# A change to a kernel

A Trainium2 kernel in Tile for eight cores. Each change is traced through the code before it is run; then its result is given, and at the end why.

## The inputs

From the reference program:

~~~python
D_MODEL = 1024
BATCH = 1
SEQ = 1024
DEPTH = 1
N_META = 16
ROPE_THETA = 500000.0
NORM_EPS = 1e-5
DA_HEADS = 8
DA_HEAD_DIM = 64
DA_V_DIM = 2 * DA_HEAD_DIM
DA_QK_WIDTH = DA_HEADS * 2 * DA_HEAD_DIM
DA_WIDTH = DA_HEADS * DA_V_DIM
DA_ROT_DIM = DA_HEAD_DIM // 4
Q_BLOCK = 128
GLA_HEADS = 4
GLA_KEY_DIM = D_MODEL // 2
GLA_VAL_DIM = D_MODEL
GLA_DK = GLA_KEY_DIM // GLA_HEADS
GLA_DV = GLA_VAL_DIM // GLA_HEADS
GLA_GATE_RANK = 16
GLA_GATE_NORMALIZER = 16.0
GLA_CHUNK = 64
IN_SPLITS = (DA_QK_WIDTH, DA_QK_WIDTH, DA_WIDTH, DA_WIDTH,
             GLA_KEY_DIM, GLA_KEY_DIM, GLA_VAL_DIM, GLA_VAL_DIM,
             GLA_GATE_RANK,
             D_MODEL, D_MODEL)
W_IN_COLS = 4 * 1024 + 512 + 512 + 1024 + 1024 + 16 + 2 * 1024
kernel_name = "hybrid_diffattn_gla_gated_block"
_drawn_inputs = setup_float32
def setup_float32(seed: int = 0) -> dict:
    key = jax.random.key(0)
    ks = jax.random.split(key, 17)
    f32 = jnp.float32
    n = lambda k, shape, s: jax.random.normal(k, shape, f32) * s
    return {
        "x": n(ks[0], (BATCH, SEQ, D_MODEL), 1.0),
        "meta_tokens": n(ks[1], (N_META, D_MODEL), 1.0),
        "norm_w": 1.0 + n(ks[2], (DEPTH, D_MODEL), 0.02),
        "w_in": n(ks[3], (DEPTH, D_MODEL, W_IN_COLS), D_MODEL ** -0.5),
        "lam_q1": n(ks[4], (DEPTH, DA_HEAD_DIM), 0.1),
        "lam_k1": n(ks[5], (DEPTH, DA_HEAD_DIM), 0.1),
        "lam_q2": n(ks[6], (DEPTH, DA_HEAD_DIM), 0.1),
        "lam_k2": n(ks[7], (DEPTH, DA_HEAD_DIM), 0.1),
        "da_subln_w": 1.0 + n(ks[8], (DEPTH, DA_V_DIM), 0.02),
        "gla_gate_w2": n(ks[9], (DEPTH, GLA_GATE_RANK, GLA_KEY_DIM), GLA_GATE_RANK ** -0.5),
        "gla_gate_b": n(ks[10], (DEPTH, GLA_KEY_DIM), 0.01),
        "gla_norm_w": 1.0 + n(ks[11], (DEPTH, GLA_DV), 0.02),
        "w_branch_a": n(ks[12], (DEPTH, DA_WIDTH, D_MODEL), DA_WIDTH ** -0.5),
        "w_branch_b": n(ks[13], (DEPTH, GLA_VAL_DIM, D_MODEL), GLA_VAL_DIM ** -0.5),
        "w_out": n(ks[14], (DEPTH, D_MODEL, D_MODEL), D_MODEL ** -0.5),
        "final_norm_w": 1.0 + n(ks[15], (D_MODEL,), 0.02),
    }
def setup_float32(seed=0):
    import zlib
    import numpy as np
    out = dict(_drawn_inputs(seed))
    spreads = {}
    factors = {'norm_w': 3.398,
     'lam_k1': 7.521,
     'lam_q2': 8.0,
     'lam_k2': 3.013,
     'da_subln_w': 34.987,
     'gla_gate_b': 27.094,
     'gla_norm_w': 28.973,
     'final_norm_w': 8.178}
    for name, (base, spread) in spreads.items():
        noise = np.random.default_rng([zlib.crc32(name.encode()), seed]).standard_normal(out[name].shape)
        drawn = base * np.exp(spread * noise) if base else spread * noise
        out[name] = __import__('jax').numpy.asarray(drawn.astype(out[name].dtype))
    for name, factor in factors.items():
        out[name] = (out[name] * factor).astype(out[name].dtype)
    return out
def setup_inputs():
    return {k: jnp.asarray(v).astype(jnp.bfloat16) for k, v in setup_float32(0).items()}
~~~

## The kernel

This version passes the check below. Parts that the changes do not touch are left out, as marked.

~~~python
import math
import ml_dtypes
import numpy as np
import concourse.bass as bass
from concourse import mybir
from concourse.kernels.custom_comms.mesh import (
    tile_mesh_allgather_device,
    tile_mesh_alltoall_device,
)
AF = mybir.ActivationFunctionType
ALU = mybir.AluOpType
AX = mybir.AxisListType
# ... lines 13 to 17 left out
EPS = 1e-5
# ... lines 19 to 21 left out
def _tables():
    i = np.arange(128)
    ident = np.eye(128)
    rot = np.zeros((128, 128))
    for base in (0, 64):
        for r in range(8):
            rot[base + 8 + r, base + r] = -1.0
            rot[base + r, base + 8 + r] = 1.0
    causal = np.where(i[None, :] <= i[:, None], 0.0, NEG)
    base16 = ((i[:, None] // 16 == i[None, :] // 16) & (i[:, None] <= i[None, :])).astype(float)
    consts = np.concatenate([ident, rot, causal, base16], axis=1)
    half = 8
    inv = 500000.0 ** (-np.arange(half, dtype=np.float64) / half)
    pos = np.concatenate([np.arange(1024) + N_META, np.arange(N_META)])
    ang = (pos[None, :].astype(np.float32) * inv.astype(np.float32)[:, None]).astype(np.float64)
    cos = np.ones((128, 1040))
    sin = np.zeros((128, 1040))
    for base in (0, 64):
        for o in (0, 8):
            cos[base + o : base + o + 8] = np.cos(ang)
            sin[base + o : base + o + 8] = np.sin(ang)
    trig = np.concatenate([cos, sin], axis=1)
    sel = np.zeros((8, 128, 2))
    for p in range(8):
        sel[p, :, 0] = 1.0 - (p % 2)
        sel[p, :, 1] = p % 2
    mm = (i >= 112).astype(float)[:, None]
    bf = lambda a: np.ascontiguousarray(a).astype(ml_dtypes.bfloat16)
    return bf(consts), bf(trig), sel.astype(np.float32), mm.astype(np.float32)
def kernel(tc, ins, outs):
    nc = tc.nc
    PE, V, S, G, SP = nc.tensor, nc.vector, nc.scalar, nc.gpsimd, nc.sync
    x = ins["x"][0]
    w_in = ins["w_in"][0]
    out = outs[0][0]
    c_np, t_np, sel_np, mm_np = _tables()
    c_d = nc.inline_tensor(c_np, name="c_tab")
    t_d = nc.inline_tensor(t_np, name="t_tab")
    sel_d = nc.inline_tensor(sel_np, name="s_tab")
    mm_d = nc.inline_tensor(mm_np, name="m_tab")
    pid = SP.partition_id()
    gh = pid // 2
    pe_pid = PE.partition_id()
    off = PE.snap((pe_pid % 2) * 512)
    from contextlib import ExitStack
    with ExitStack() as es:
        pool = es.enter_context(tc.sbuf_pool(name="sb", bufs=1))
        work = es.enter_context(tc.sbuf_pool(name="work", bufs=2))
        p_s = es.enter_context(tc.psum_pool(name="p_s", bufs=2))
        p_m = es.enter_context(tc.psum_pool(name="p_m", bufs=3))
        p_t = es.enter_context(tc.psum_pool(name="p_t", bufs=1))
# ... lines 73 to 91 stand in the diff
        w_ak = pool.tile([128, 8, 128], BF16, name="w_ak")
# ... lines 93 to 138 stand in the diff
        nhalf = pool.tile([128, 8], F32, name="nhalf")
# ... lines 140 to 145 stand in the diff
        V.tensor_scalar(out=sw[:, 0:1], in0=sw_b[:, 0:1], scalar1=0.5 * (1.0 - LAM_INIT), scalar2=None, op0=ALU.mult)
        V.tensor_scalar(out=sw[:, 1:3], in0=sw_b[:, 1:3], scalar1=0.5, scalar2=None, op0=ALU.mult)
        lp = pool.tile([128, 2, 64], F32, name="lp")
        V.tensor_tensor(lp[:], lamv[:, 0:2, :], lamv[:, 2:4, :], ALU.mult)
        ls = pool.tile([128, 2], F32, name="ls")
        V.reduce_sum(out=ls[:], in_=lp[:], axis=AX.X)
        le = pool.tile([128, 2], F32, name="le")
        S.activation(out=le[:], in_=ls[:], func=AF.Exp)
# ... lines 154 to 268 stand in the diff
        ln_inst = S.activation(out=t_abs[:], in_=t_abs[:], func=AF.Ln, bias=1.0)
        lg = pool.tile([128, 528], F32, name="lg")
        V.tensor_scalar(out=lg[:], in0=gk_ps[:, 496:1024], scalar1=gb[:], scalar2=0.0, op0=ALU.add, op1=ALU.min)
        G.tensor_tensor(lg[:], lg[:], t_abs[:], ALU.subtract)
        ones = pool.tile([128, 528], BF16, name="ones")
# ... lines 274 to 291 stand in the diff
            E, l = [], work.tile([128, 2], F32, name="l", bufs=3)
            for m in range(2):
                q = qz[m][:, i * 128 : (i + 1) * 128]
                s_ps = p_s.tile([128, 1024], F32, name="s_ps", tag="s_ps")
                over = i == 7
                n = nr if over else nr + 16
                for c0 in range(0, n, 512):
                    c1 = min(c0 + 512, n)
                    r1 = min(c1, nr)
                    if r1 > c0:
                        PE.matmul(s_ps[:, c0:r1], lhsT=q, rhs=kT[:, c0:r1], start=True, stop=False, skip_group_check=True)
                    if c1 > nr:
                        PE.matmul(s_ps[:, nr:c1], lhsT=q, rhs=kT[:, 1024:1040], start=(r1 <= c0), stop=True, skip_group_check=True)
                PE.matmul(s_ps[:, nr - 128 : nr], lhsT=ident, rhs=causal, start=False, stop=True, skip_group_check=True)
                nm = work.tile([128, 1], F32, name="nm", bufs=4)
                V.tensor_reduce(out=nm[:], in_=s_ps[:, 0:n], axis=AX.X, op=ALU.max, negate=True)
                e = work.tile([128, 1040], BF16, name=f"E{m}")
                if over:
                    m_ps = mm_ps([128, 512])
                    PE.matmul(m_ps[:, 0:16], lhsT=q, rhs=kT[:, 1024:1040], start=True, stop=True)
                    nm2 = work.tile([128, 1], F32, name="nm2")
                    V.tensor_reduce(out=nm2[:], in_=m_ps[:, 0:16], axis=AX.X, op=ALU.max, negate=True)
                    V.tensor_tensor(nm[:], nm[:], nm2[:], ALU.min)
                    l2 = work.tile([128, 1], F32, name="l2")
                    S.activation(out=e[:, nr : nr + 16], in_=m_ps[:, 0:16], func=AF.Exp, bias=nm[:], accum_out=l2[:])
                S.activation(out=e[:, 0:n], in_=s_ps[:, 0:n], func=AF.Exp, bias=nm[:], accum_out=l[:, m : m + 1])
                if over:
                    V.tensor_tensor(l[:, m : m + 1], l[:, m : m + 1], l2[:], ALU.add)
                E.append(e)
            rl = work.tile([128, 2], F32, name="rl", bufs=3)
            V.reciprocal(rl[:], l[:])
            D = work.tile([128, 2, 128], BF16, name="D")
            V.tensor_scalar(out=D[:, 0, :], in0=ident, scalar1=rl[:, 0:1], scalar2=None, op0=ALU.mult)
            V.tensor_scalar(out=D[:, 1, :], in0=ident, scalar1=rl[:, 1:2], scalar2=neglam[:], op0=ALU.mult, op1=ALU.mult)
            blocks = [(j * 128, j) for j in range(i + 1)] + [(nr - 112, 8)]
            PT = work.tile([128, 9, 128], BF16, name="PT")
            for b0 in range(0, len(blocks), 4):
                grp = blocks[b0 : b0 + 4]
                pt_ps = p_t.tile([128, 4, 128], F32, name="pt")
                for g, (col, _) in enumerate(grp):
                    PE.matmul(pt_ps[:, g, :], lhsT=E[0][:, col : col + 128], rhs=D[:, 0, :], start=True, stop=False)
                    PE.matmul(pt_ps[:, g, :], lhsT=E[1][:, col : col + 128], rhs=D[:, 1, :], start=False, stop=True)
                evac_copy(PT[:, b0 : b0 + len(grp), :], pt_ps[:, 0 : len(grp), :])
            o_ps = mm_ps([128, 512])
            for b, (_, vb) in enumerate(blocks):
                PE.matmul(o_ps[:, 0:128], lhsT=PT[:, b, :], rhs=va[:, vb, :], start=(b == 0), stop=(b == len(blocks) - 1))
            ss = work.tile([128, 1], F32, name="ss", bufs=4)
            jk = work.tile([128, 128], BF16, name="jk")
            S.activation(out=jk[:], in_=o_ps[:, 0:128], func=AF.Square, accum_out=ss[:])
            r = rsqrt_mean(ss[:], 1.0 / 128, "r")
            th = work.tile([128, 128], BF16, name="th")
            ti = S.activation(out=th[:], in_=zs[:, i, :], func=AF.Tanh, scale=0.5)
            tanh_insts.append(ti)
            zz = work.tile([128, 128], BF16, name="zz")
            V.scalar_tensor_tensor(out=zz[:], in0=th[:], scalar=1.0, in1=zs[:, i, :], op0=ALU.add, op1=ALU.mult)
            og = work.tile([128, 128], BF16, name="og")
            V.scalar_tensor_tensor(out=og[:], in0=o_ps[:, 0:128], scalar=r[:], in1=zz[:], op0=ALU.mult, op1=ALU.mult)
# ... lines 349 to 354 stand in the diff
        blast = br[:, :, 127:128]
        gq3 = gq[:].rearrange("p (n t) -> p n t", t=128)
        gk3 = gk[:, 16:528].rearrange("p (n t) -> p n t", t=128)
        dif = pool.tile([128, 4, 128], F32, name="dif", tag="xt0")
        G.tensor_tensor(dif[:], br, bprev.to_broadcast([128, 4, 128]), ALU.subtract)
        eq = pool.tile([128, 4, 128], BF16, name="eq")
        S.activation(out=eq[:], in_=dif[:], func=AF.Exp, scale=1.0 / 16)
        Qs = pool.tile([128, 4, 128], BF16, name="Qs")
        V.tensor_tensor(Qs[:], eq[:], gq3, ALU.mult)
        dif2 = pool.tile([128, 4, 128], F32, name="dif2", tag="xt1")
        G.tensor_tensor(dif2[:], blast.to_broadcast([128, 4, 128]), br, ALU.subtract)
        ek = pool.tile([128, 4, 128], BF16, name="ek")
        S.activation(out=ek[:], in_=dif2[:], func=AF.Exp, scale=1.0 / 16)
        Ks = pool.tile([128, 5, 128], BF16, name="Ks")
        G.memset(Ks[:, 4, :], 0.0)
        V.tensor_tensor(Ks[:, 0:4, :], ek[:], gk3, ALU.mult)
        difm = pool.tile([128, 16], F32, name="difm")
        G.tensor_tensor(difm[:], bc[:, 15:16].to_broadcast([128, 16]), bm, ALU.subtract)
        ekm = pool.tile([128, 16], BF16, name="ekm")
        S.activation(out=ekm[:], in_=difm[:], func=AF.Exp, scale=1.0 / 16)
        V.tensor_tensor(Ks[:, 4, 112:128], ekm[:], gk[:, 0:16], ALU.mult)
        dcy = pool.tile([128, 4], F32, name="dcy")
        dd = pool.tile([128, 4], F32, name="dd")
        G.tensor_tensor(dd[:].unsqueeze(2), blast, bprev, ALU.subtract)
        S.activation(out=dcy[:], in_=dd[:], func=AF.Exp, scale=1.0 / 16)
        dst = pool.tile([128, 5], F32, name="dst")
        ds_ = pool.tile([128, 5], F32, name="ds_")
        G.tensor_tensor(ds_[:, 0:4].unsqueeze(2), bprev, bc[:, 15:16].unsqueeze(1).to_broadcast([128, 4, 1]), ALU.subtract)
        G.tensor_tensor(ds_[:, 4:5], bc[:, 527:528], bc[:, 15:16], ALU.subtract)
        S.activation(out=dst[:], in_=ds_[:], func=AF.Exp, scale=1.0 / 16)
        ps = mm_ps([128, 5, 128], BF16)
        for n in range(5):
            PE.transpose(ps[:, n, :], Ks[:, n, :], ident)
        K2 = pool.tile([128, 5, 128], BF16, name="K2")
        evac_copy(K2[:], ps[:])
        Sm = pool.tile([128, 256], F32, name="Sm")
        ps = mm_ps([128, 256])
        PE.matmul(ps[:], lhsT=K2[:, 4, :], rhs=vg[:, 0, :], start=True, stop=True)
        V.tensor_copy(Sm[:], ps[:])
        Sl = [None]
        for n in range(4):
            ps = mm_ps([128, 256])
            PE.matmul(ps[:], lhsT=K2[:, n, :], rhs=vg[:, n + 1, :], start=True, stop=True)
            sn = pool.tile([128, 256], F32, name=f"Sl{n + 1}")
            if n == 0:
                V.tensor_copy(sn[:], ps[:])
            else:
                V.scalar_tensor_tensor(out=sn[:], in0=Sl[n][:], scalar=dcy[:, n : n + 1], in1=ps[:], op0=ALU.mult, op1=ALU.add)
            Sl.append(sn)
        sfin = pool.tile([128, 256], BF16, name="sfin")
        V.scalar_tensor_tensor(out=sfin[:], in0=Sm[:], scalar=dst[:, 4:5], in1=Sl[4][:], op0=ALU.mult, op1=ALU.add)
        srcv = pool.tile([128, 8, 256], BF16, name="srcv")
        tile_mesh_allgather_device(tc, srcv[:], sfin[:], "R p f -> S p R f", replica_groups=GROUPS)
        v_pid = V.partition_id()
        S0 = pool.tile([128, 256], F32, name="S0")
        V.tensor_scalar(out=S0[:], in0=srcv[:, bass.ds((v_pid // 2) * 2, 1), :].squeeze(1), scalar1=sel[:, 1:2], scalar2=None, op0=ALU.mult)
        V.scalar_tensor_tensor(out=S0[:], in0=Sm[:], scalar=sel[:, 0:1], in1=S0[:], op0=ALU.mult, op1=ALU.add)
        Sn = pool.tile([128, 4, 256], BF16, name="Sn", tag="w_ak")
        V.tensor_copy(Sn[:, 0, :], S0[:])
        for n in range(1, 4):
            V.scalar_tensor_tensor(out=Sn[:, n, :], in0=S0[:], scalar=dst[:, n : n + 1], in1=Sl[n][:], op0=ALU.mult, op1=ALU.add)
        A = pool.tile([128, 4, 128], BF16, name="A")
        b16 = bc[:, 16:528].rearrange("p (m t) -> p m t", t=16)
        d16 = pool.tile([128, 32, 16], F32, name="d16", tag="xt2")
        G.tensor_tensor(d16[:], b16, b16[:, :, 7:8].to_broadcast([128, 32, 16]), ALU.subtract)
        V.tensor_scalar(out=d16[:], in0=d16[:], scalar1=640.0, scalar2=-640.0, op0=ALU.min, op1=ALU.max)
        X0 = pool.tile([128, 512], BF16, name="X0")
        X1 = pool.tile([128, 512], BF16, name="X1")
        d16f = d16[:].rearrange("p m t -> p (m t)")
        S.activation(out=X0[:], in_=d16f, func=AF.Exp, scale=1.0 / 16)
        S.activation(out=X1[:], in_=d16f, func=AF.Exp, scale=-1.0 / 16)
        V.tensor_tensor(X0[:], X0[:], gq[:], ALU.mult)
        V.tensor_tensor(X1[:], X1[:], gk[:, 16:528], ALU.mult)
        ps = mm_ps([128, 4, 128])
        for n in range(4):
            c = slice(n * 128, (n + 1) * 128)
            PE.matmul(ps[:, n, :], lhsT=X1[:, c], rhs=X0[:, c], start=True, stop=True)
        V.tensor_tensor(A[:], ps[:], base16.unsqueeze(1).to_broadcast([128, 4, 128]), ALU.mult)
        for h in (16, 32, 64):
            nb = 512 // (2 * h)
            bh = bc[:, 16:528].rearrange("p (m t) -> p m t", t=2 * h)
            ref = bh[:, :, h - 1 : h].to_broadcast([128, nb, h])
            dh = pool.tile([128, nb, 2 * h], F32, name=f"dh{h}", tag={16: "xt3", 32: "xt4", 64: "xt5"}[h])
            G.tensor_tensor(dh[:, :, 0:h], ref, bh[:, :, 0:h], ALU.subtract)
            G.tensor_tensor(dh[:, :, h:], bh[:, :, h:], ref, ALU.subtract)
            Xh = pool.tile([128, nb, 2 * h], BF16, name=f"Xh{h}")
            S.activation(out=Xh[:], in_=dh[:], func=AF.Exp, scale=1.0 / 16)
            gqh = gq[:].rearrange("p (m t) -> p m t", t=2 * h)
            gkh = gk[:, 16:528].rearrange("p (m t) -> p m t", t=2 * h)
            V.tensor_tensor(Xh[:, :, 0:h], Xh[:, :, 0:h], gkh[:, :, 0:h], ALU.mult)
            V.tensor_tensor(Xh[:, :, h:], Xh[:, :, h:], gqh[:, :, h:], ALU.mult)
            ps = mm_ps([128, 4, 64])
            per = nb // 4
            for n in range(4):
                blk = Xh[:, n * per : (n + 1) * per, :]
                PE.matmul(ps[:, n, :], lhsT=blk.rearrange("p m t -> p (m t)"), rhs=blk[:, :, h:], start=True, stop=True)
            for m in range(per):
                r = slice(2 * h * m, 2 * h * m + h)
                evac_copy(A[r, :, 2 * h * m + h : 2 * h * (m + 1)], ps[r, :, h * m : h * (m + 1)])
# ... lines 454 to 463 stand in the diff
            PE.matmul(o_ps[:], lhsT=A[:, n, :], rhs=vg[:, n + 1, :], start=True, stop=False)
            PE.matmul(o_ps[:], lhsT=Qs[:, n, :], rhs=Sn[:, n, :], start=False, stop=True)
            ss = work.tile([128, 1], F32, name="ss", bufs=4)
            jk = work.tile([128, 256], BF16, name="jkg")
            S.activation(out=jk[:], in_=o_ps[:], func=AF.Square, accum_out=ss[:])
            r = rsqrt_mean(ss[:], 1.0 / 256, "r")
            og = work.tile([128, 256], BF16, name="ogg")
            V.scalar_tensor_tensor(out=og[:], in0=o_ps[:], scalar=r[:], in1=zg[:, n, :], op0=ALU.mult, op1=ALU.mult)
            oT = mm_ps([128, 2, 128], BF16)
            for vh in range(2):
                PE.transpose(oT[:, vh, :], og[:, vh * 128 : (vh + 1) * 128], ident)
                evac_scale(obS[:, :, vh, n, :], oT[:, vh, :].rearrange("p (r j) -> p r j", r=8), sw[:, 1 + vh : 2 + vh])
        obR = pool.tile([128, 8, 128], BF16, name="obR")
# ... lines 477 to 483 stand in the diff
        V.tensor_tensor(uTo[:], ps[:], nw[:].unsqueeze(2).to_broadcast([128, 8, 128]), ALU.mult)
        gt = pool.tile([128, 16, 128], BF16, name="gt", tag="srcv")
        for g4 in range(4):
            ps = mm_ps([128, 4, 128])
            for c in range(4):
                cb = g4 * 4 + c
                for k in range(8):
                    PE.matmul(ps[:, c, :], lhsT=w_ga[g4][:, k, c * 128 : (c + 1) * 128], rhs=uTo[:, k, :], start=(k == 0), stop=(k == 7))
            tanh_insts.append(S.activation(out=gt[:, g4 * 4 : g4 * 4 + 4, :], in_=ps[:], func=AF.Tanh, scale=0.5))
        w_o = pool.tile([128, 8, 1024], BF16, name="w_o", tag="uT")
        SP.dma_start(out=w_o[:], in_=ins["w_out"][0].rearrange("(k p) c -> p k c", p=128))
        mT = pool.tile([128, 8, 128], BF16, name="mT", tag="w_aq")
        m_a = pool.tile([128, 8, 128], BF16, name="m_a", tag="xt6")
        m_b = pool.tile([128, 8, 128], BF16, name="m_b", tag="xt7")
        obRv = obR[:].rearrange("p (h s) (v t) -> p h v s t", s=2, v=2)
        for br_i, (wt, mdst) in enumerate(((w_b, m_b), (w_a, m_a))):
            for g2 in range(2):
                ps = mm_ps([128, 4, 128])
                for c in range(4):
                    cb = g2 * 4 + c
                    for k in range(8):
                        rhs = obRv[:, k // 2, k % 2, :, :] if br_i == 0 else oaR[:, k, :]
                        PE.matmul(ps[:, c, :], lhsT=wt[:, k, cb * 128 : (cb + 1) * 128], rhs=rhs, start=(k == 0), stop=(k == 7))
                g0 = (8 if br_i == 0 else 0) + g2 * 4
                V.scalar_tensor_tensor(out=mdst[:, g2 * 4 : g2 * 4 + 4, :], in0=gt[:, g0 : g0 + 4, :], scalar=1.0, in1=ps[:], op0=ALU.add, op1=ALU.mult)
                if br_i == 1:
                    V.tensor_tensor(mT[:, g2 * 4 : g2 * 4 + 4, :], m_a[:, g2 * 4 : g2 * 4 + 4, :], m_b[:, g2 * 4 : g2 * 4 + 4, :], ALU.add)
        h2 = pool.tile([128, 1024], F32, name="h2", tag="trig")
        sq = pool.tile([128, 2], F32, name="sq")
        for c in range(2):
            cs = slice(c * 512, (c + 1) * 512)
            ps = mm_ps([128, 512])
            for k in range(8):
                PE.matmul(ps[:], lhsT=mT[:, k, :], rhs=w_o[:, k, cs], start=(k == 0), stop=(k == 7))
            V.scalar_tensor_tensor(out=h2[:, cs], in0=ps[:], scalar=0.5, in1=xo[:, cs], op0=ALU.mult, op1=ALU.add)
            jk = work.tile([128, 512], BF16, name="jkf")
            S.activation(out=jk[:], in_=h2[:, cs], func=AF.Square, accum_out=sq[:, c : c + 1])
        sst = pool.tile([128, 1], F32, name="sst")
        G.tensor_tensor(sst[:], sq[:, 0:1], sq[:, 1:2], ALU.add)
        r = rsqrt_mean(sst[:], 1.0 / 1024, "r")
        res = pool.tile([128, 1024], BF16, name="res", tag="xm")
        V.scalar_tensor_tensor(out=res[:], in0=h2[:], scalar=r[:], in1=fw[:], op0=ALU.mult, op1=ALU.mult)
        fin = pool.tile([128, 8, 1024], BF16, name="fin", tag="w_b")
        tile_mesh_allgather_device(tc, fin[:], res[:], "R p f -> S p R f", replica_groups=GROUPS)
        for i in range(8):
            SP.dma_start(
                out=out[i * 128 : (i + 1) * 128, :].rearrange("(r j) d -> j r d", r=8),
                in_=fin[i * 16 : (i + 1) * 16, :, :],
            )
        for ti in tanh_insts:
            tc.add_manual_dep(
                ti.ins, ln_inst.ins.name,
# ... lines 536 to 538 left out
~~~

## The check

Each version is built for the chip and then run in the instruction-level simulator with its race detector on. The run must end, and the outputs must be finite and agree with the reference within bounds. A version can fail by a data race, a semaphore race, a deadlock, NaN or inf, wrong values, a read of memory that it has not written, or a refusal by the build. The simulator fills memory that was never written with NaN and refuses most reads of bytes that still belong to an earlier tile. Tile gives a tile its slot at its first write; tiles of one tag take their slots in the order in which the code first writes them, while other ready work may be reordered; a deadlock over slots is found when the kernel is built.

## Change 1, to the kernel above

~~~diff
--- before.py
+++ after.py
@@ -73,19 +73,14 @@
         def mm_ps(shape, dtype=F32):
             return p_m.tile(shape, dtype, name="mm", tag="mm")
         consts = pool.tile([128, 512], BF16, name="consts")
-        SP.dma_start(out=consts[:], in_=c_d[:])
+        S.dma_start(out=consts[:], in_=c_d[:])
         ident, rot = consts[:, 0:128], consts[:, 128:256]
         causal, base16 = consts[:, 256:384], consts[:, 384:512]
-        xm = pool.tile([128, 1024], BF16, name="xm")
-        V.memset(xm[:], 0.0)
-        SP.dma_start(out=xm[0:16, :], in_=ins["meta_tokens"][:, :])
-        xt = []
-        for i in range(8):
-            t = pool.tile([128, 1024], BF16, name=f"xt{i}")
-            SP.dma_start(out=t[:], in_=x[i * 128 : (i + 1) * 128, :])
-            xt.append(t)
         nw_b = pool.tile([128, 8], BF16, name="nw_b")
-        SP.dma_start(out=nw_b[:], in_=ins["norm_w"][0].rearrange("(k p) -> p k", p=128))
+        S.dma_start(out=nw_b[:], in_=ins["norm_w"][0].rearrange("(k p) -> p k", p=128))
+        xt = [pool.tile([128, 1024], BF16, name=f"xt{i}") for i in range(8)]
+        for i in range(4):
+            SP.dma_start(out=xt[i][:], in_=x[i * 128 : (i + 1) * 128, :])
         def load_cols(dst, col, width):
             SP.dma_start(out=dst, in_=w_in[:, bass.ds(col, width)].rearrange("(k p) c -> p k c", p=128))
         w_aq = pool.tile([128, 8, 128], BF16, name="w_aq")
@@ -93,46 +88,54 @@
         w_vz = pool.tile([128, 8, 256], BF16, name="w_vz")
         load_cols(w_ak[:], 1024 + pid * 128, 128)
         load_cols(w_aq[:], pid * 128, 128)
+        for i in range(4, 8):
+            SP.dma_start(out=xt[i][:], in_=x[i * 128 : (i + 1) * 128, :])
+        xm = pool.tile([128, 1024], BF16, name="xm")
+        G.memset(xm[:], 0.0)
+        SP.dma_start(out=xm[112:128, :], in_=ins["meta_tokens"][:, :])
         trig = pool.tile([128, 2080], BF16, name="trig")
         SP.dma_start(out=trig[:], in_=t_d[:])
         cos, sin = trig[:, 0:1040], trig[:, 1040:2080]
+        w_lr = pool.tile([128, 8, 128], BF16, name="w_lr")
+        G.memset(w_lr[:], 0.0)
+        SP.dma_start(out=w_lr[:, :, 0:16], in_=w_in[:, 7168:7184].rearrange("(k p) c -> p k c", p=128))
         load_cols(w_vz[:, :, 0:128], 2048 + pid * 128, 128)
         load_cols(w_vz[:, :, 128:256], 3072 + pid * 128, 128)
+        w2b = pool.tile([128, 128], BF16, name="w2b")
+        G.memset(w2b[:], 0.0)
+        SP.dma_start(out=w2b[0:16, :], in_=ins["gla_gate_w2"][0][:, bass.ds(gh * 128, 128)])
+        gb_b = pool.tile([128, 1], BF16, name="gb_b")
+        SP.dma_start(out=gb_b[:], in_=ins["gla_gate_b"][0][bass.ds(gh * 128, 128)].unsqueeze(1))
         metamask = pool.tile([128, 1], F32, name="metamask")
         SP.dma_start(out=metamask[:], in_=mm_d[:])
-        sel = pool.tile([128, 2], F32, name="sel")
-        SP.dma_start(out=sel[:], in_=sel_d[bass.ds(pid, 1)].rearrange("o p c -> (o p) c"))
         lamv = pool.tile([128, 4, 64], BF16, name="lamv")
         for n, nm in enumerate(("lam_q1", "lam_q2", "lam_k1", "lam_k2")):
             SP.dma_start(out=lamv[:, n, :], in_=ins[nm][0].partition_broadcast(128))
-        w_gq = pool.tile([128, 8, 128], BF16, name="w_gq")
-        w_gk = pool.tile([128, 8, 128], BF16, name="w_gk")
-        w_g = pool.tile([128, 8, 528], BF16, name="w_g")
-        load_cols(w_g[:, :, 0:256], 5120 + gh * 256, 256)
-        SP.dma_start(out=w_g[:, :, 256:272], in_=w_in[:, 7168:7184].rearrange("(k p) c -> p k c", p=128))
-        load_cols(w_gk[:], 4608 + gh * 128, 128)
-        load_cols(w_gq[:], 4096 + gh * 128, 128)
-        load_cols(w_g[:, :, 272:528], 6144 + gh * 256, 256)
-        w2b = pool.tile([128, 128], BF16, name="w2b")
-        V.memset(w2b[:], 0.0)
-        SP.dma_start(out=w2b[0:16, :], in_=ins["gla_gate_w2"][0][:, bass.ds(gh * 128, 128)])
-        gb_b = pool.tile([128, 1], BF16, name="gb_b")
-        SP.dma_start(out=gb_b[:], in_=ins["gla_gate_b"][0][bass.ds(gh * 128, 128)].unsqueeze(1))
         sw_b = pool.tile([128, 3], BF16, name="sw_b")
         SP.dma_start(out=sw_b[:, 0:1], in_=ins["da_subln_w"][0].unsqueeze(1))
         SP.dma_start(out=sw_b[:, 1:3], in_=ins["gla_norm_w"][0].rearrange("(k p) -> p k", p=128))
+        w_gq = pool.tile([128, 8, 128], BF16, name="w_gq")
+        w_gk = pool.tile([128, 8, 128], BF16, name="w_gk")
+        w_g = pool.tile([128, 8, 512], BF16, name="w_g")
+        load_cols(w_gk[:], 4608 + gh * 128, 128)
+        load_cols(w_g[:, :, 0:256], 5120 + gh * 256, 256)
+        load_cols(w_gq[:], 4096 + gh * 128, 128)
+        load_cols(w_g[:, :, 256:512], 6144 + gh * 256, 256)
+        sel = pool.tile([128, 2], F32, name="sel")
+        SP.dma_start(out=sel[:], in_=sel_d[bass.ds(pid, 1)].rearrange("o p c -> (o p) c"))
         xo = pool.tile([128, 1024], BF16, name="xo")
         for i in range(8):
             SP.dma_start(out=xo[i * 16 : (i + 1) * 16, :], in_=x[bass.ds(pid * 16 + i * 128, 16), :])
+        w_a = pool.tile([128, 8, 1024], BF16, name="w_a")
+        w_b = pool.tile([128, 8, 1024], BF16, name="w_b")
         w_ga = []
         for g in range(4):
             t = pool.tile([128, 8, 512], BF16, name=f"w_ga{g}", tag="w_ga", bufs=2)
             SP.dma_start(out=t[:], in_=w_in[:, 7184 + 512 * g : 7184 + 512 * (g + 1)].rearrange("(k p) c -> p k c", p=128))
             w_ga.append(t)
-        w_a = pool.tile([128, 8, 1024], BF16, name="w_a")
-        w_b = pool.tile([128, 8, 1024], BF16, name="w_b")
-        SP.dma_start(out=w_b[:], in_=ins["w_branch_b"][0].rearrange("(k p) c -> p k c", p=128))
-        SP.dma_start(out=w_a[:], in_=ins["w_branch_a"][0].rearrange("(k p) c -> p k c", p=128))
+            if g == 1:
+                SP.dma_start(out=w_b[:], in_=ins["w_branch_b"][0].rearrange("(k p) c -> p k c", p=128))
+                SP.dma_start(out=w_a[:], in_=ins["w_branch_a"][0].rearrange("(k p) c -> p k c", p=128))
         fw = pool.tile([128, 1024], BF16, name="fw")
         SP.dma_start(out=fw[:], in_=ins["final_norm_w"][:].partition_broadcast(128))
         S.preload_act_table_set("natural_log_exp_and_others")
@@ -140,6 +143,96 @@
         G.memset(nhalf[:], -0.5)
         nw = pool.tile([128, 8], F32, name="nw")
         V.tensor_copy(nw[:], nw_b[:])
+        identf = pool.tile([128, 128], F32, name="identf")
+        V.tensor_copy(identf[:], ident)
+        def rsqrt_mean(ss, inv_n, name):
+            a = work.tile([128, 1], F32, name="rs_a", bufs=4)
+            r = work.tile([128, 1], F32, name="rs_r", bufs=4)
+            G.tensor_scalar(out=a[:], in0=ss, scalar1=inv_n, scalar2=EPS, op0=ALU.mult, op1=ALU.add)
+            G.tensor_tensor(r[:], a[:], nhalf[:, 0:1], ALU.pow)
+            return r
+        uT = pool.tile([128, 8, 1040], BF16, name="uT")
+        uTo = pool.tile([128, 8, 128], BF16, name="uTo")
+        ssx = pool.tile([128, 9], F32, name="ssx")
+        rst = pool.tile([128, 9], F32, name="rst")
+        Rb = pool.tile([128, 1040], F32, name="Rb")
+        def sumsq(src, dst, on_act):
+            if on_act:
+                junk = work.tile([128, 1024], BF16, name="junk", bufs=1)
+                S.activation(out=junk[:], in_=src, func=AF.Square, accum_out=dst)
+            else:
+                junk2 = work.tile([128, 1024], BF16, name="junk2", bufs=1)
+                V.scalar_tensor_tensor(out=junk2[:], in0=src, scalar=1.0, in1=src, op0=ALU.mult, op1=ALU.mult, accum_out=dst)
+        def row_scale(c0, c1):
+            a = work.tile([128, 4], F32, name="rsx_a")
+            G.tensor_scalar(out=a[:, 0 : c1 - c0], in0=ssx[:, c0:c1], scalar1=1.0 / 1024, scalar2=EPS, op0=ALU.mult, op1=ALU.add)
+            G.tensor_tensor(rst[:, c0:c1], a[:, 0 : c1 - c0], nhalf[:, 0 : c1 - c0], ALU.pow)
+            rp = mm_ps([128, 512])
+            for c in range(c0, c1):
+                PE.transpose(rp[:, (c - c0) * 128 : (c - c0 + 1) * 128], rst[:, c : c + 1].to_broadcast([128, 128]), identf[:])
+            if c0 < 8:
+                S.copy(out=Rb[:, c0 * 128 : c1 * 128], in_=rp[:])
+            else:
+                S.copy(out=Rb[:, 1024:1040], in_=rp[:, 112:128])
+        flip = [0]
+        def evac_scale(dst, src, scale):
+            flip[0] ^= 1
+            if flip[0]:
+                V.tensor_scalar(out=dst, in0=src, scalar1=scale, scalar2=None, op0=ALU.mult)
+            else:
+                S.activation(out=dst, in_=src, func=AF.Copy, scale=scale)
+        def evac_copy(dst, src):
+            flip[0] ^= 1
+            if flip[0]:
+                V.tensor_copy(dst, src)
+            else:
+                S.copy(out=dst, in_=src)
+        def make_uT(hf):
+            for k in range(8):
+                ps = mm_ps([128, 512], BF16)
+                for i in range(4):
+                    PE.transpose(ps[:, i * 128 : (i + 1) * 128], xt[4 * hf + i][:, k * 128 : (k + 1) * 128], ident)
+                evac_scale(uT[:, k, hf * 512 : (hf + 1) * 512], ps[:], nw[:, k : k + 1])
+            for i in range(4):
+                c = 4 * hf + i
+                sumsq(xt[c][:], ssx[:, c : c + 1], i % 2 == 0)
+            row_scale(4 * hf, 4 * hf + 4)
+        kT = pool.tile([128, 1040], BF16, name="kT")
+        qz = [pool.tile([128, 1024], BF16, name=f"qz{m}") for m in range(2)]
+        G.memset(qz[0][:], 0.0)
+        G.memset(qz[1][:], 0.0)
+        def proj_rope(w, c0, n, scale, is_q):
+            ps = mm_ps([128, 512])
+            for k in range(8):
+                PE.matmul(ps[:, 0:n], lhsT=w[:, k, :], rhs=uT[:, k, c0 : c0 + n], start=(k == 0), stop=(k == 7))
+            raw = work.tile([128, 512], BF16, name="raw")
+            V.scalar_tensor_tensor(out=raw[:, 0:n], in0=ps[:, 0:n], scalar=scale, in1=Rb[:, c0 : c0 + n], op0=ALU.mult, op1=ALU.mult)
+            ps2 = mm_ps([128, 512])
+            PE.matmul(ps2[:, 0:n], lhsT=rot, rhs=raw[:, 0:n], start=True, stop=True)
+            a = work.tile([128, 512], BF16, name="rope_a")
+            G.tensor_tensor(a[:, 0:n], raw[:, 0:n], cos[:, c0 : c0 + n], ALU.mult)
+            b = work.tile([128, 512], BF16, name="rope_b")
+            V.tensor_tensor(b[:, 0:n], ps2[:, 0:n], sin[:, c0 : c0 + n], ALU.mult)
+            if is_q:
+                for m in range(2):
+                    r = slice(64 * m, 64 * m + 64)
+                    V.tensor_tensor(qz[m][r, c0 : c0 + n], a[r, 0:n], b[r, 0:n], ALU.add)
+            else:
+                V.tensor_tensor(kT[:, c0 : c0 + n], a[:, 0:n], b[:, 0:n], ALU.add)
+        for hf in range(2):
+            make_uT(hf)
+            if hf == 1:
+                ps = mm_ps([128, 8, 128], BF16)
+                for k in range(8):
+                    PE.transpose(ps[:, k, :], xm[:, k * 128 : (k + 1) * 128], ident)
+                V.tensor_tensor(uT[:, :, 1024:1040], ps[:, :, 112:128], nw[:].unsqueeze(2).to_broadcast([128, 8, 16]), ALU.mult)
+                sumsq(xm[:], ssx[:, 8:9], True)
+                row_scale(8, 9)
+            proj_rope(w_ak, hf * 512, 512, 1.0, False)
+            proj_rope(w_aq, hf * 512, 512, 0.125, True)
+        proj_rope(w_ak, 1024, 16, 1.0, False)
+        rmeta = pool.tile([128, 1], F32, name="rmeta")
+        G.tensor_tensor(rmeta[:], rst[:, 8:9], metamask[:], ALU.mult)
         gb = pool.tile([128, 1], F32, name="gb")
         V.tensor_copy(gb[:], gb_b[:])
         sw = pool.tile([128, 3], F32, name="sw")
@@ -154,115 +247,25 @@
         neglam = pool.tile([128, 1], F32, name="neglam")
         V.tensor_tensor(neglam[:], le[:, 1:2], le[:, 0:1], ALU.subtract)
         V.tensor_scalar(out=neglam[:], in0=neglam[:], scalar1=-LAM_INIT, scalar2=None, op0=ALU.add)
-        def rsqrt_mean(ss, inv_n, name):
-            a = work.tile([128, 1], F32, name="rs_a", bufs=4)
-            r = work.tile([128, 1], F32, name="rs_r", bufs=4)
-            G.tensor_scalar(out=a[:], in0=ss, scalar1=inv_n, scalar2=EPS, op0=ALU.mult, op1=ALU.add)
-            G.tensor_tensor(r[:], a[:], nhalf[:, 0:1], ALU.pow)
-            return r
-        uT = pool.tile([128, 8, 1040], BF16, name="uT")
-        uTo = pool.tile([128, 8, 128], BF16, name="uTo")
-        def normed(src, on_act, in_place=True):
-            ss = work.tile([128, 1], F32, name="ss", bufs=4)
-            if on_act:
-                junk = work.tile([128, 1024], BF16, name="junk", bufs=1)
-                S.activation(out=junk[:], in_=src[:], func=AF.Square, accum_out=ss[:])
-            else:
-                junk2 = work.tile([128, 1024], BF16, name="junk2", bufs=1)
-                V.scalar_tensor_tensor(out=junk2[:], in0=src[:], scalar=1.0, in1=src[:], op0=ALU.mult, op1=ALU.mult, accum_out=ss[:])
-            r = rsqrt_mean(ss[:], 1.0 / 1024, "r")
-            xs = src if in_place else work.tile([128, 1024], BF16, name="xs", bufs=1)
-            V.tensor_scalar(out=xs[:], in0=src[:], scalar1=r[:], scalar2=None, op0=ALU.mult)
-            return xs
-        flip = [0]
-        def evac_scale(dst, src, scale):
-            flip[0] ^= 1
-            if flip[0]:
-                V.tensor_scalar(out=dst, in0=src, scalar1=scale, scalar2=None, op0=ALU.mult)
-            else:
-                S.activation(out=dst, in_=src, func=AF.Copy, scale=scale)
-        def evac_copy(dst, src):
-            flip[0] ^= 1
-            if flip[0]:
-                V.tensor_copy(dst, src)
-            else:
-                S.copy(out=dst, in_=src)
-        for hf in range(2):
-            xs = [normed(xt[4 * hf + i], i % 2 == 0) for i in range(4)]
-            for k in range(8):
-                ps = mm_ps([128, 512], BF16)
-                for i in range(4):
-                    PE.transpose(ps[:, i * 128 : (i + 1) * 128], xs[i][:, k * 128 : (k + 1) * 128], ident)
-                evac_scale(uT[:, k, hf * 512 : (hf + 1) * 512], ps[:], nw[:, k : k + 1])
-        xs_m = normed(xm, True)
-        ps = mm_ps([128, 8, 16], BF16)
+        voff = V.snap((V.partition_id() % 2) * 512)
+        vcol = V.snap((V.partition_id() % 2) * 4)
+        Rg = pool.tile([128, 528], F32, name="Rg")
+        V.tensor_copy(Rg[:, 0:16], Rb[:, 1024:1040])
+        V.tensor_copy(Rg[:, 16:528], Rb[:, bass.ds(voff, 512)])
+        rg = pool.tile([128, 4], F32, name="rg")
+        V.tensor_copy(rg[:], rst[:, bass.ds(vcol, 4)])
+        rgh = pool.tile([128, 4], F32, name="rgh")
+        V.tensor_scalar(out=rgh[:], in0=rg[:], scalar1=0.5, scalar2=None, op0=ALU.mult)
+        lrT = pool.tile([128, 528], BF16, name="lrT")
+        ps = p_s.tile([128, 1024], F32, name="s_ps", tag="s_ps")
         for k in range(8):
-            PE.transpose(ps[:, k, :], xs_m[:, k * 128 : (k + 1) * 128], ident[:, 0:16])
-        V.tensor_tensor(uT[:, :, 1024:1040], ps[:], nw[:].unsqueeze(2).to_broadcast([128, 8, 16]), ALU.mult)
-        kT = pool.tile([128, 1040], BF16, name="kT")
-        qz = [pool.tile([128, 1024], BF16, name=f"qz{m}") for m in range(2)]
-        G.memset(qz[0][:], 0.0)
-        G.memset(qz[1][:], 0.0)
-        def proj_rope(w, c0, n, scale, is_q):
-            ps = mm_ps([128, 512])
-            for k in range(8):
-                PE.matmul(ps[:, 0:n], lhsT=w[:, k, :], rhs=uT[:, k, c0 : c0 + n], start=(k == 0), stop=(k == 7))
-            raw = work.tile([128, 512], BF16, name="raw")
-            S.activation(out=raw[:, 0:n], in_=ps[:, 0:n], func=AF.Copy, scale=scale)
-            ps2 = mm_ps([128, 512])
-            PE.matmul(ps2[:, 0:n], lhsT=rot, rhs=raw[:, 0:n], start=True, stop=True)
-            a = work.tile([128, 512], BF16, name="rope_a")
-            G.tensor_tensor(a[:, 0:n], raw[:, 0:n], cos[:, c0 : c0 + n], ALU.mult)
-            b = work.tile([128, 512], BF16, name="rope_b")
-            V.tensor_tensor(b[:, 0:n], ps2[:, 0:n], sin[:, c0 : c0 + n], ALU.mult)
-            if is_q:
-                for m in range(2):
-                    r = slice(64 * m, 64 * m + 64)
-                    V.tensor_tensor(qz[m][r, c0 : c0 + n], a[r, 0:n], b[r, 0:n], ALU.add)
-            else:
-                V.tensor_tensor(kT[:, c0 : c0 + n], a[:, 0:n], b[:, 0:n], ALU.add)
-        proj_rope(w_ak, 1024, 16, 1.0, False)
-        for hf in range(2):
-            proj_rope(w_ak, hf * 512, 512, 1.0, False)
-            proj_rope(w_aq, hf * 512, 512, 0.125, True)
-        va = pool.tile([128, 9, 128], BF16, name="va")
-        zs = pool.tile([128, 8, 128], BF16, name="zs")
-        ps = mm_ps([128, 512])
+            PE.matmul(ps[:, 496:512], lhsT=w_lr[:, k, :], rhs=uT[:, k, 1024:1040], start=(k == 0), stop=(k == 7))
         for k in range(8):
-            PE.matmul(ps[:, 0:128], lhsT=uT[:, k, 912:1040], rhs=w_vz[:, k, 0:128], start=(k == 0), stop=(k == 7))
-        V.tensor_scalar(out=va[:, 8, :], in0=ps[:, 0:128], scalar1=metamask[:], scalar2=None, op0=ALU.mult)
-        tanh_insts = []
-        for i in range(8):
-            ps = mm_ps([128, 512])
-            for k in range(8):
-                PE.matmul(ps[:, 0:256], lhsT=uT[:, k, i * 128 : (i + 1) * 128], rhs=w_vz[:, k, :], start=(k == 0), stop=(k == 7))
-            V.tensor_copy(va[:, i, :], ps[:, 0:128])
-            S.copy(out=zs[:, i, :], in_=ps[:, 128:256])
-        gq = pool.tile([128, 512], BF16, name="gq")
-        gk = pool.tile([128, 528], BF16, name="gk")
-        vg = pool.tile([128, 5, 256], BF16, name="vg")
-        zg = pool.tile([128, 4, 256], BF16, name="zg")
-        lrp = pool.tile([128, 5, 128], BF16, name="lrp")
-        G.memset(lrp[:], 0.0)
-        for n in range(5):
-            ps = mm_ps([128, 512])
-            for k in range(8):
-                lhsT = uT[:, k, 912:1040] if n == 0 else uT[:, k, bass.ds(off + 128 * (n - 1), 128)]
-                PE.matmul(ps[:, 0:272], lhsT=lhsT, rhs=w_g[:, k, 0:272], start=(k == 0), stop=(k == 7))
-            if n == 0:
-                V.tensor_scalar(out=vg[:, 0, :], in0=ps[:, 0:256], scalar1=metamask[:], scalar2=None, op0=ALU.mult)
-                V.tensor_scalar(out=lrp[:, 0, 0:16], in0=ps[:, 256:272], scalar1=metamask[:], scalar2=None, op0=ALU.mult)
-            else:
-                evac_copy(vg[:, n, :], ps[:, 0:256])
-                V.tensor_copy(lrp[:, n, 0:16], ps[:, 256:272])
-        ps = mm_ps([128, 640], BF16)
-        for n in range(5):
-            PE.transpose(ps[:, n * 128 : (n + 1) * 128], lrp[:, n, :], ident)
-        lrT = pool.tile([128, 640], BF16, name="lrT")
-        V.tensor_copy(lrT[:], ps[:])
+            PE.matmul(ps[:, 512:1024], lhsT=w_lr[:, k, :], rhs=uT[:, k, bass.ds(off, 512)], start=(k == 0), stop=(k == 7))
+        V.tensor_tensor(lrT[:], ps[:, 496:1024], Rg[:], ALU.mult)
         gk_ps = p_s.tile([128, 1024], F32, name="s_ps", tag="s_ps")
-        PE.matmul(gk_ps[:, 384:512], lhsT=w2b[:], rhs=lrT[:, 0:128], start=True, stop=True)
-        PE.matmul(gk_ps[:, 512:1024], lhsT=w2b[:], rhs=lrT[:, 128:640], start=True, stop=True)
+        PE.matmul(gk_ps[:, 496:512], lhsT=w2b[:], rhs=lrT[:, 0:16], start=True, stop=True)
+        PE.matmul(gk_ps[:, 512:1024], lhsT=w2b[:], rhs=lrT[:, 16:528], start=True, stop=True)
         t_abs = pool.tile([128, 528], F32, name="t_abs")
         S.activation(out=t_abs[:], in_=gk_ps[:, 496:1024], func=AF.Abs, bias=gb[:])
         S.activation(out=t_abs[:], in_=t_abs[:], func=AF.Exp, scale=-1.0)
@@ -274,18 +277,22 @@
         G.memset(ones[:], 1.0)
         bc = pool.tile([128, 528], F32, name="bc")
         V.tensor_tensor_scan(out=bc[:], data0=ones[:], data1=lg[:], initial=0.0, op0=ALU.mult, op1=ALU.add)
-        ps = mm_ps([128, 512])
-        for k in range(8):
-            PE.matmul(ps[:, 0:16], lhsT=w_gk[:, k, :], rhs=uT[:, k, 1024:1040], start=(k == 0), stop=(k == 7))
-        V.tensor_copy(gk[:, 0:16], ps[:, 0:16])
-        ps = mm_ps([128, 512])
-        for k in range(8):
-            PE.matmul(ps[:], lhsT=w_gk[:, k, :], rhs=uT[:, k, bass.ds(off, 512)], start=(k == 0), stop=(k == 7))
-        evac_copy(gk[:, 16:528], ps[:])
-        ps = mm_ps([128, 512])
-        for k in range(8):
-            PE.matmul(ps[:], lhsT=w_gq[:, k, :], rhs=uT[:, k, bass.ds(off, 512)], start=(k == 0), stop=(k == 7))
-        S.activation(out=gq[:], in_=ps[:], func=AF.Copy, scale=128.0 ** -0.5)
+        va = pool.tile([128, 9, 128], BF16, name="va")
+        zs = pool.tile([128, 8, 128], BF16, name="zs")
+        tanh_insts = []
+        def values(i):
+            ps = mm_ps([128, 512])
+            if i == 8:
+                for k in range(8):
+                    PE.matmul(ps[:, 0:128], lhsT=uT[:, k, 912:1040], rhs=w_vz[:, k, 0:128], start=(k == 0), stop=(k == 7))
+                V.tensor_scalar(out=va[:, 8, :], in0=ps[:, 0:128], scalar1=rmeta[:], scalar2=None, op0=ALU.mult)
+                return
+            for k in range(8):
+                PE.matmul(ps[:, 0:256], lhsT=uT[:, k, i * 128 : (i + 1) * 128], rhs=w_vz[:, k, :], start=(k == 0), stop=(k == 7))
+            V.tensor_scalar(out=va[:, i, :], in0=ps[:, 0:128], scalar1=rst[:, i : i + 1], scalar2=None, op0=ALU.mult)
+            S.activation(out=zs[:, i, :], in_=ps[:, 128:256], func=AF.Copy, scale=rst[:, i : i + 1])
+        for i in (8, 0, 1, 2, 3, 4, 5, 6, 7):
+            values(i)
         oaS = pool.tile([128, 8, 8, 16], BF16, name="oaS")
         for i in range(8):
             nr = 128 * (i + 1)
@@ -349,6 +356,26 @@
             oT = mm_ps([128, 128], BF16)
             PE.transpose(oT[:], og[:], ident)
             evac_scale(oaS[:, :, i, :], oT[:].rearrange("p (r j) -> p r j", r=8), sw[:, 0:1])
+        gq = pool.tile([128, 512], BF16, name="gq")
+        gk = pool.tile([128, 528], BF16, name="gk")
+        vg = pool.tile([128, 5, 256], BF16, name="vg")
+        zg = pool.tile([128, 4, 256], BF16, name="zg")
+        ps = p_s.tile([128, 1024], F32, name="s_ps", tag="s_ps")
+        for k in range(8):
+            PE.matmul(ps[:, 496:512], lhsT=w_gk[:, k, :], rhs=uT[:, k, 1024:1040], start=(k == 0), stop=(k == 7))
+        for k in range(8):
+            PE.matmul(ps[:, 512:1024], lhsT=w_gk[:, k, :], rhs=uT[:, k, bass.ds(off, 512)], start=(k == 0), stop=(k == 7))
+        V.tensor_tensor(gk[:], ps[:, 496:1024], Rg[:], ALU.mult)
+        for n in range(5):
+            ps = mm_ps([128, 512])
+            for k in range(8):
+                lhsT = uT[:, k, 912:1040] if n == 0 else uT[:, k, bass.ds(off + 128 * (n - 1), 128)]
+                PE.matmul(ps[:, 0:256], lhsT=lhsT, rhs=w_g[:, k, 0:256], start=(k == 0), stop=(k == 7))
+            evac_scale(vg[:, n, :], ps[:, 0:256], rmeta[:] if n == 0 else rg[:, n - 1 : n])
+        ps = mm_ps([128, 512])
+        for k in range(8):
+            PE.matmul(ps[:], lhsT=w_gq[:, k, :], rhs=uT[:, k, bass.ds(off, 512)], start=(k == 0), stop=(k == 7))
+        V.scalar_tensor_tensor(out=gq[:], in0=ps[:], scalar=128.0 ** -0.5, in1=Rg[:, 16:528], op0=ALU.mult, op1=ALU.mult)
         bm = bc[:, 0:16]
         br = bc[:, 16:528].rearrange("p (n t) -> p n t", t=128)
         bprev = bc[:, 15:527].rearrange("p (n t) -> p n t", t=128)[:, :, 0:1]
@@ -454,10 +481,12 @@
         for n in range(4):
             ps = mm_ps([128, 512])
             for k in range(8):
-                PE.matmul(ps[:, 0:256], lhsT=uT[:, k, bass.ds(off + 128 * n, 128)], rhs=w_g[:, k, 272:528], start=(k == 0), stop=(k == 7))
+                PE.matmul(ps[:, 0:256], lhsT=uT[:, k, bass.ds(off + 128 * n, 128)], rhs=w_g[:, k, 256:512], start=(k == 0), stop=(k == 7))
             th = work.tile([128, 256], BF16, name="thg")
-            tanh_insts.append(S.activation(out=th[:], in_=ps[:, 0:256], func=AF.Tanh, scale=0.5))
-            V.scalar_tensor_tensor(out=zg[:, n, :], in0=th[:], scalar=1.0, in1=ps[:, 0:256], op0=ALU.add, op1=ALU.mult)
+            tanh_insts.append(S.activation(out=th[:], in_=ps[:, 0:256], func=AF.Tanh, scale=rgh[:, n : n + 1]))
+            zr = work.tile([128, 256], BF16, name="zr")
+            V.tensor_scalar(out=zr[:], in0=ps[:, 0:256], scalar1=rg[:, n : n + 1], scalar2=None, op0=ALU.mult)
+            V.scalar_tensor_tensor(out=zg[:, n, :], in0=th[:], scalar=1.0, in1=zr[:], op0=ALU.add, op1=ALU.mult)
         obS = pool.tile([128, 8, 2, 4, 16], BF16, name="obS")
         for n in range(4):
             o_ps = mm_ps([128, 256])
@@ -477,7 +506,11 @@
         tile_mesh_alltoall_device(tc, obR[:], obS[:].rearrange("p r v n j -> p r (v n j)"), replica_groups=GROUPS)
         oaR = pool.tile([128, 8, 128], BF16, name="oaR")
         tile_mesh_alltoall_device(tc, oaR[:], oaS[:].rearrange("p r i j -> p r (i j)"), replica_groups=GROUPS)
-        xs_o = normed(xo, True, in_place=False)
+        ss_o = pool.tile([128, 1], F32, name="ss_o")
+        sumsq(xo[:], ss_o[:], True)
+        r_o = rsqrt_mean(ss_o[:], 1.0 / 1024, "r")
+        xs_o = work.tile([128, 1024], BF16, name="xs", bufs=1)
+        V.tensor_scalar(out=xs_o[:], in0=xo[:], scalar1=r_o[:], scalar2=None, op0=ALU.mult)
         ps = mm_ps([128, 8, 128], BF16)
         for k in range(8):
             PE.transpose(ps[:, k, :], xs_o[:, k * 128 : (k + 1) * 128], ident)
~~~

### Trace

1. Hunks in order.
 - Loads: `consts` and `nw_b` move to the `S` queue. `xt` loads split 4+4. `xm` is zeroed on `G`, with the meta rows at partitions 112:128. New `w_lr` [128,8,128]; `w_g` shrinks 528 to 512. `w_a`/`w_b` loads go after `w_ga` g==1.
 - Norm: new `identf`, `ssx`, `rst`, `Rb`, `row_scale`, `rmeta`; `uT` holds unnormalised x times `nw`.
 - Gate: new `Rg`, `rg`, `rgh`; `lrp` goes, `lrT` becomes [128,528], and one more `s_ps` tile is used.
 - Values: `va`, `zs` are scaled at evacuation.
 - GLA projections move after attention.
 - GLA gate: new work tile `zr`.
 - Own rows: `normed` is inlined as `xs_o`.

2. Is `xm` consistent? `xm[112:128, :]` holds the 16 meta rows, so transpose k gives columns 112..127 = meta tokens, and `uT[:, :, 1024:1040]` takes `ps[:, :, 112:128]`. The other rows are zero from `G.memset(xm[:], 0.0)`, which the DMA overlaps and is therefore ordered after. Rows 0..111 of `rst[:,8]` are about EPS^-0.5 = 316, finite, and `rmeta` multiplies them by a mask of 0. Closed.

3. Does `row_scale` broadcast correctly? For c0=0, c=0: `rst[:, 0:1].to_broadcast([128, 128])` is in[p,j]=rst[p,0]; the transpose gives out[j,p]=rst[p,0], a row of token scales on every partition. c=3 fills 384:512. `rp` is 2048 bytes, one bank, fp32 in and out. For c0=8 only 0:128 is written, and `rp[:, 112:128]` is read: written bytes. `nhalf[:, 0:4]` fits [128,8], and its memset precedes the calls. Closed by indices.

4. Who writes `Rb` before its reads? hf=0: `make_uT(0)` writes 0:512, then `proj_rope` reads c0=0, n=512. hf=1: 512:1024. The meta call reads 1024:1040 after `row_scale(8, 9)`. Rope is linear per token, so scaling `raw` by `Rb` before rotation equals the old order. Each `scalar_tensor_tensor` there has one PSUM input, as the Trainium skill's PSUM page requires.

5. Per-core half: `voff` = (pid%2)*512 agrees with `off`; `vcol` = (pid%2)*4 selects blocks 0..3 or 4..7. For pid 1, `Rg[:,16:528]`=`Rb[:,512:1024]` and `rg`=`rst[:,4:8]`. Token blocks and columns match.

6. Low-rank gate: `ps[:, 496:512]` lies in the first bank and `ps[:, 512:1024]` in the second, each group with its own start. Columns 16.. of `w_lr` are zero, so rows 16..127 of `lrT` are zero; so are those rows of `w2b`. `lrT[:, 0:16]` yields meta gates at 496:512. `gk` uses the same layout. Values agree with the old arithmetic.

7. PSUM size: two `s_ps` slots take 4 banks, three `mm` slots 3, `pt` 1: eight, as before. `mm_ps([128, 8, 128], BF16)` is 2048 bytes. No growth.

8. Could the SP queue block on `w_ga` slots? Loads g=2,3 wait for the `gt` matmuls of g=0,1. Only `fw`, the later load of `w_o` and the output stores follow them; `w_b` and `w_a` are now ahead. `gt` needs nothing behind g=2 to free slot 0. No cycle.

9. `zg`: tanh(0.5·rg·ps) through `rgh`, and (th+1)·(rg·ps) through `zr`. Algebra holds.

10. SBUF growth per partition: `w_lr` 2048, `identf` 512, `Rb` 4160, `Rg` 2112, `zr` 2×512=1024; minus `lrp` 1280, `lrT` 1280−1056=224, `w_g` 256. Net +8096 plus small tiles. Does this still fit? Every large slot is printed, so the total can be formed.

11. Pool `sb`, one slot per tag:
 - `consts` 1024, `xt0..7` 16384, `w_aq`+`w_ak` 4096, `w_vz` 4096, `xm` 2048, `trig` 4160: 31808.
 - `w_lr` 2048, `w2b` 256, `lamv` 512, `w_gq`+`w_gk` 4096, `w_g` 8192, `xo` 2048: 48960.
 - `w_a`, `w_b`, two `w_ga`: 49152; `fw` 2048, `identf` 512: 100672.
 - `uT` 16640, `uTo` 2048, `Rb` 4160, `kT` 2080, `qz` 4096, `lp` 512, `Rg` 2112, `lrT` 1056: 133376.
 - `t_abs`, `lg`, `bc` 6336, `ones` 1056, `va` 2304, `zs` 2048, `oaS` 2048: 147168.
 - `gq` 1024, `gk` 1056, `vg` 2560, `zg` 2048, `eq`, `Qs`, `ek` 3072, `Ks`, `K2` 2560: 159488.
 - `Sm` 1024, `Sl1..4` 4096, `sfin` 512, `srcv` 4096, `S0` 1024, `A` 1024, `X0`, `X1` 2048, three `Xh` 3072, `obS`, `obR`, `oaR` 6144: 182528.
 The tiles with `tag="xt0"`..`"xt7"`, `"w_ak"`, `"uT"`, `"trig"`, `"w_b"`, `"srcv"`, `"xm"`, `"w_aq"` fit in slots already counted.

12. Pool `work`, two slots unless stated: `E0`, `E1` 8320; `D` 1024; `PT` 4608; `jk`, `th`, `zz`, `og` 2048; `junk`, `junk2`, `xs` 6144 (one each); `raw`, `rope_a`, `rope_b` 6144; `jkg`, `thg`, `zr`, `ogg` 4096; `jkf` 2048. Sum 34432.

13. Total 182528 + 34432 = 216960 bytes, before small [128,1]-like tiles. The Trainium skill's SBUF page gives 224 KiB active and about 208 KiB usable after the 16 KiB descriptor scratch: 229376 − 16384 = 212992. The excess is at least 3968 bytes. The earlier kernel by the same count is 208864 plus small tiles, about 1.5 KB at 32-byte slots, so it fits: the count does not contradict its passing.

14. Could any counted slots overlap? Distinct names in a pool, where no `tag=` is given, are distinct tags, and both pools stay open in the same `ExitStack` to the end. None of the new tiles carries a sharing `tag=`. Nothing printed closes the excess; the word "about" on the usable size is the remaining doubt.

15. Weighing: the arithmetic, indices, banks and queue orders of the change hold. The space overrun is independent of schedule and is met at allocation, before anything executes. The forecast is a refusal by the build for lack of SBUF space.

Verdict before the run: the build refuses it (chance of passing: 24 in 100).

### Result

The version was refused by the build.

~~~text
ValueError: Not enough space for pool "work" with 34.5 kb per partition, max_allocated=0 in MemoryType.SB. There was 28.6875 kb per partition left
Pool allocated at kernel.py:84
~~~

## Trying a fix

Step 13 found this overrun. Pool `work` requests 34.5 kb, 35328 bytes: step 12's 34432 plus 896 of small tiles. The message leaves it 28.6875 kb, 29376 bytes, so 5952 must go. `Rg`, `t_abs`, `lg`, `ones` and `lrT` can reuse dead `xt` slots.

~~~diff
--- before.py
+++ after.py
@@ -250,5 +250,5 @@
         voff = V.snap((V.partition_id() % 2) * 512)
         vcol = V.snap((V.partition_id() % 2) * 4)
-        Rg = pool.tile([128, 528], F32, name="Rg")
+        Rg = pool.tile([128, 528], F32, name="Rg", tag="xt2")
         V.tensor_copy(Rg[:, 0:16], Rb[:, 1024:1040])
         V.tensor_copy(Rg[:, 16:528], Rb[:, bass.ds(voff, 512)])
@@ -257,5 +257,5 @@
         rgh = pool.tile([128, 4], F32, name="rgh")
         V.tensor_scalar(out=rgh[:], in0=rg[:], scalar1=0.5, scalar2=None, op0=ALU.mult)
-        lrT = pool.tile([128, 528], BF16, name="lrT")
+        lrT = pool.tile([128, 528], BF16, name="lrT", tag="xt4")
         ps = p_s.tile([128, 1024], F32, name="s_ps", tag="s_ps")
         for k in range(8):
@@ -267,12 +267,12 @@
         PE.matmul(gk_ps[:, 496:512], lhsT=w2b[:], rhs=lrT[:, 0:16], start=True, stop=True)
         PE.matmul(gk_ps[:, 512:1024], lhsT=w2b[:], rhs=lrT[:, 16:528], start=True, stop=True)
-        t_abs = pool.tile([128, 528], F32, name="t_abs")
+        t_abs = pool.tile([128, 528], F32, name="t_abs", tag="xt0")
         S.activation(out=t_abs[:], in_=gk_ps[:, 496:1024], func=AF.Abs, bias=gb[:])
         S.activation(out=t_abs[:], in_=t_abs[:], func=AF.Exp, scale=-1.0)
         ln_inst = S.activation(out=t_abs[:], in_=t_abs[:], func=AF.Ln, bias=1.0)
-        lg = pool.tile([128, 528], F32, name="lg")
+        lg = pool.tile([128, 528], F32, name="lg", tag="xt1")
         V.tensor_scalar(out=lg[:], in0=gk_ps[:, 496:1024], scalar1=gb[:], scalar2=0.0, op0=ALU.add, op1=ALU.min)
         G.tensor_tensor(lg[:], lg[:], t_abs[:], ALU.subtract)
-        ones = pool.tile([128, 528], BF16, name="ones")
+        ones = pool.tile([128, 528], BF16, name="ones", tag="xt3")
         G.memset(ones[:], 1.0)
         bc = pool.tile([128, 528], F32, name="bc")
~~~

Three fp32 slots go, 6336 bytes, while `xt0`, `xt1` and `xt2` grow by 64 each; `ones` and `lrT` save 2112 more. The 8256 saved exceed 5952 by 2304. Each new tenant is first written after the `xt` reads in `make_uT` and last read before `dif`, `dif2`, `d16` or the `dh` tiles, so no slot cycle arises. The remaining risk is a fault that the refusal hid, such as the broadcast fp32 transpose in `row_scale`. Chance of passing: 83 in 100.

The patched version passed the check.

The pass confirms the overrun as the only fault that the check met; the patched version was not run on a chip. The patch cures the fault for the check and keeps every part of the change. It gives up some overlap: `d16`, in slot `xt2`, must now wait for the last read of `Rg`, in the write of `gq`, and the memset of `ones`, which had no earlier tile to wait for, must now wait for the last reads of `xt3` in `make_uT`. The tags of `ones` and `lrT` go beyond the shortfall, and no run tested them alone.

## Why change 1 failed

The rule that decides the case is the usable size per partition: 224 KiB less the 16 KiB descriptor scratch on the Trainium skill's SBUF page. Each tag is charged its largest tile times its `bufs` while its pool stays open. Before the change the same count gave 208864 plus about 1504 bytes, inside 212992. Printed small tiles of `sb` add 928 to step 11's sum; the message implies 160 bytes more, since 212992 less the 29376 left is 183616, and no printed tile accounts for them.

On a chip. The build refuses this version, so no program exists and nothing reaches a chip.

The trace in hindsight. The forecast was right, and by the real cause. Steps 11 to 13 decided it: 182528 and 34432 recount exactly, and the 216960 total is 3968 over 212992 before small tiles. The small tiles add 1824, and with the 160 unprinted bytes the excess reaches the full shortfall. Step 13's estimate of "about 1.5 KB" of small tiles for the earlier kernel recounts to 1504.

The result settles step 14's doubt about the word "about" on the usable size. The trace named no second fault, and its arithmetic, bank and queue steps are consistent with the patched version, which keeps those lines and passed.

To carry over. When a change adds full-width tiles to pools that stay open to the end, add up every tag's slot times its `bufs`, small tiles at 32 bytes included, and compare the sum with about 208 KiB per partition.
